# A change to a kernel

A Trainium2 kernel in raw Bass. Each change is traced through the code before it is run; then its result is given, and at the end why.

## The inputs

From the reference program:

~~~python
D_MODEL = 1024
BATCH = 1
SEQ = 256
DEPTH = 2
CHUNK = 128
N_SGU_GROUPS = 8
SGU_WIDTH = D_MODEL
SGU_GROUP = SGU_WIDTH // N_SGU_GROUPS
DIFF_HEAD_DIM = 64
N_DIFF_HEADS = D_MODEL // (2 * DIFF_HEAD_DIM)
DIFF_QK_WIDTH = N_DIFF_HEADS * 2 * DIFF_HEAD_DIM
DIFF_V_WIDTH = N_DIFF_HEADS * 2 * DIFF_HEAD_DIM
Q_BLOCK = 128
ROPE_THETA = 10000.0
N_BRANCH = 2
IN_WIDTH = 2 * SGU_WIDTH + 2 * DIFF_QK_WIDTH + DIFF_V_WIDTH + N_BRANCH * D_MODEL
SPLITS = [SGU_WIDTH, 2 * SGU_WIDTH, 2 * SGU_WIDTH + DIFF_QK_WIDTH,
          2 * SGU_WIDTH + 2 * DIFF_QK_WIDTH,
          2 * SGU_WIDTH + 2 * DIFF_QK_WIDTH + DIFF_V_WIDTH]
D_FF = 2816
ALPHA = (2.0 * DEPTH) ** 0.25
BETA = (8.0 * DEPTH) ** -0.25
LN_EPS = 1e-5
DEPTH_2 = 1
GRID_W = 64
CTX_LEN = 256
NA_HEADS = 8
NA_HEAD_DIM = 64
NA_WIN_ROWS = 8
NA_WIN_COLS = 16
GLA_HEADS = 4
GLA_DK = 64
GLA_DV = 128
GLA_GATE_RANK = 16
GLA_GATE_TAU = 16.0
GLA_LOG_ALPHA_MIN = -1.0
GLA_CHUNK = 64
N_MOD = 6
NORM_EPS = 1e-6
def setup_inputs(seed=0):
    out = dict(first_inputs(seed))
    for name, value in second_inputs(seed + 1).items():
        if name != "x":
            out[name + "_2"] = value
    return out
def setup_inputs(seed=0):
    import zlib
    import numpy as np
    out = dict(_drawn_inputs(seed))
    spreads = {}
    factors = {'gate_b': 8.0,
     'sgu_ln_g': 8.0,
     'sgu_ln_b': 8.0,
     'sgu_b': 8.0,
     'lam': 3.629,
     'diff_ln_g': 8.0,
     'b_mod_2': 2.829,
     'norm1_g_2': 5.413,
     'norm2_g_2': 3.695,
     'na_q_norm_g_2': 8.0,
     'na_k_norm_g_2': 8.0,
     'na_rpb_2': 8.0,
     'gla_norm_g_2': 8.0}
    for name, (base, spread) in spreads.items():
        noise = np.random.default_rng([zlib.crc32(name.encode()), seed]).standard_normal(out[name].shape)
        drawn = base * np.exp(spread * noise) if base else spread * noise
        out[name] = __import__('jax').numpy.asarray(drawn.astype(out[name].dtype))
    for name, factor in factors.items():
        out[name] = (out[name] * factor).astype(out[name].dtype)
    return out
~~~

## The kernel

This version passes the check below. Parts that the changes do not touch are left out, as marked.

~~~python
import math
from contextlib import ExitStack
import numpy as np
import concourse.bass as bass
from concourse import mybir
F32 = mybir.dt.float32
F32R = mybir.dt.float32r
ALU = mybir.AluOpType
ACTF = mybir.ActivationFunctionType
AX = mybir.AxisListType
D = 1024
T = 256
# ... lines 13 to 15 left out
LN_EPS = 1e-5
RMS_EPS = 1e-6
NEG = -1e30
MODS = ({10: (0, 0, 0), 12: (0, 0, 1)}, {10: (1, 3, 0), 12: (1, 3, 1)},
        {6: (2, 5, 0), 8: (2, 5, 1), 12: (2, 6, 0), 14: (2, 6, 1)}, {10: (3, 9, 0), 12: (3, 9, 1)})
# ... lines 21 to 29 stand in the diff
    c = np.zeros((128, C_ALL), np.float32)
    p = np.arange(128)
    c[:, C_ID:C_ID + 128] = np.eye(128)
    c[:, C_CM + 128:C_CM + 256] = np.where(p[None, :] <= p[:, None], 0.0, NEG)
    pos = np.arange(T, dtype=np.float32)
    inv = (np.float32(10000.0) ** (-np.arange(0, 64, 2, dtype=np.float32) / np.float32(64))).astype(np.float32)
# ... lines 36 to 42 stand in the diff
    c[:, C_COSG:C_COSG + T] = np.cos(ang)
    c[:, C_SING:C_SING + T] = np.sin(ang) * np.where(p % 32 < 16, -1.0, 1.0)[:, None]
    c[p ^ 16, C_PERMG + p] = 1.0
    c[:, C_SCAN:C_SCAN + 768] = 1.0
    c[:, [C_SCAN + i for i in (0, 64, 128, 192, 256, 512, 576, 640, 704)]] = 0.0
# ... lines 48 to 57 left out
class Signal:
    def __init__(self, sem):
        self.sem, self.n, self.value = sem, 0, {}
    def did(self, *names, by=1):
        self.n += by
        for name in names:
            self.value[name] = self.n
        return self.sem
# ... lines 66 to 71 left out
class Engine:
    def __init__(self, e):
        self.e, self.past, self.counting = e, {}, isinstance(e, Nobody)
    def wait_ge(self, signal, name):
        value = 1 if self.counting else signal.value[name]
        if self.past.get(signal, 0) < value:
            self.e.wait_ge(signal.sem, value)
            self.past[signal] = value
class Ring:
    def __init__(self, n):
        self.n, self.i, self.freed, self.slot, self.before = n, -1, [()] * n, {}, {}
    def use(self, name, *freed_by):
        self.i = (self.i + 1) % self.n
        self.slot[name], self.before[name] = self.i, self.freed[self.i]
        self.freed[self.i] = freed_by
# ... lines 87 to 233 left out
    at, held, turn = {}, set(), [4]
# ... lines 235 to 237 left out
        at[name] = turn[0] % 8
# ... lines 239 to 244 left out
        held.update(at[name] for name in names)
# ... lines 246 to 288 left out
def program(nc, I, out):
    ctx = ExitStack()
    def sb(stack, name, shape, dt=F32):
        return stack.enter_context(nc.sbuf_tensor(name, list(shape), dt))
    def shifted(stack, name, n):
        room = sb(stack, name, [128, n * T + 64], F32R)
        return lambda by: room[:, by:by + n * T].rearrange("p (k c) -> p k c", k=n)
    def some(stack, name, n, shape, dt=F32):
        return [sb(stack, f"{name}{i}", shape, dt) for i in range(n)]
    def signal(name):
        return Signal(ctx.enter_context(nc.semaphore(name)))
    with ctx:
# ... lines 301 to 305 left out
        CST, ROWS, TAB, GB, CXIN, C2IN, WAIN, NMIN, STORED = [signal("s_" + n) for n in (
            "cst", "rows", "tables", "gb", "ctx", "c2", "wa", "nm", "stored")]
        XIN = [signal(f"s_x{i}") for i in range(2)]
        FIRST = [signal(f"s_first{i}") for i in range(2)]
# ... lines 310 to 320 stand in the diff
        modc = sb(ctx, "modc", [128, 48, 2])
        raw = some(ctx, "raw", 3, [128, 2048])
        whi = some(ctx, "whi", 4, [128, 1024 + 64], F32R)
        wlo = some(ctx, "wlo", 4, [128, 1024 + 64], F32R)
# ... lines 325 to 327 left out
        sel = sb(ctx, "sel", [128, 4])
# ... lines 329 to 338 left out
        ident = cst[:, C_ID:C_ID + 128]
# ... lines 340 to 345 left out
        XTh, XTl, MXh, MXl = room_h(MOVES), room_l(MOVES), room_h(STANDS), room_l(STANDS)
        csa = sb(xst, "csa", [128, C_FIRST - C_SHARED])
        st6 = sb(xst, "st6", [128, 2, 2, 6])
        mv = sb(xst, "mv", [128, 2, 2])
# ... lines 350 to 356 stand in the diff
        with ExitStack() as st:
            ffn1 = ffn_bufs(st, "ffn1")
            sums1 = some(st, "sums1", 2, [128, 512])
        with ExitStack() as st:
            SG = sb(st, "SG", [128, 8, T])
            Q = sb(st, "Q", [128, 8, T])
# ... lines 363 to 369 stand in the diff
            OS = some(st, "OS", 2, [128, 2, 128])
            sv = some(st, "sv", 2, [128, 32])
        V = XTf[:, :, :].rearrange("p k t -> p (k t)").rearrange("p (t c) -> p t c", t=2)
        HAh, HAl, HBh, HBl = HCh[:, :, 0:T], HCl[:, :, 0:T], HCh[:, :, T:512], HCl[:, :, T:512]
# ... lines 374 to 379 left out
        ev = some(xst, "ev", 4, [128, T])
        with ExitStack() as st:
            ffn3 = ffn_bufs(st, "ffn3")
            sums3 = some(st, "sums3", 2, [128, 512])
        xst.close()
        st = ExitStack()
        c2 = sb(st, "c2", [128, C_IN - C_FIRST])
        rb = c2[:, 0:T]
        tmp = some(st, "tmp", 4, [128, T])
        QNT = sb(st, "QNT", [128, 4, T])
        KNT = sb(st, "KNT", [128, 4, 512])
        V2 = sb(st, "V2", [128, 4, 512])
# ... lines 392 to 425 left out
        st.close()
        FFN = [ffn1, ffn1, ffn1, ffn3, ffn4]
        SUMS = [sums1, sums1, sums1, sums3]
        def cc(a, n):
            return c2[:, a - C_FIRST:a - C_FIRST + n]
# ... lines 431 to 440 left out
        def lo_part(n):
            a, b, at = chunks[parts[n][0]][3][parts[n][1]][2:]
            return wlo[n % 4][:, at:at + a * b].rearrange("p (k c) -> p k c", k=a)
        def raw_whole(c):
# ... lines 445 to 459 stand in the diff
        evr = Ring(4)
        for j in (1, 0):
            for k in range(8):
                evr.use((j, k), (XLO, ("two", j, k)))
        ntr = Ring(3)
        for n in range(2):
            ntr.use(("qg", n), (P2, ("rotq", n)))
        for t in range(2):
            ntr.use(("q", t), (TURN, ("q", t)))
        for n in range(2):
            ntr.use(("kg", n), (P2, ("rotk", n)))
        for t in (2, 3):
            ntr.use(("k", t), (TURN, ("k", t)))
        for h in range(4):
            ntr.use(("at", h), (P2, ("at", h)))
        t2r = Ring(4)
        for n in range(2):
            t2r.use(("uq", n), (P2, ("rotq", n)))
        for n in range(2):
            t2r.use(("uk", n), (P2, ("rotk", n)))
        for h in range(4):
            t2r.use(("og", h), (XLO, ("og", h)))
# ... lines 482 to 489 left out
        def chunk_here(q, c, j=None):
            if c:
                q.wait_ge(RAW[c % 3], c)
            else:
                q.wait_ge(FIRST[j], j)
# ... lines 495 to 499 left out
        def part_free(q, n):
            if n >= 4:
                q.wait_ge(MM, ("w", n - 4))
        def ring_free(q, ring, name):
            for signal_, done in ring.before[name]:
                q.wait_ge(signal_, done)
        def first_block_gone(q):
            q.wait_ge(MM, ("vg", 3))
# ... lines 508 to 511 left out
        def linear_attention_gone(q):
# ... lines 513 to 515 left out
            q.wait_ge(SMALL, "o")
            q.wait_ge(A2, ("kn", 3))
        def sync(e):
            q = Engine(e)
            def load(c):
# ... lines 521 to 525 left out
                elif c >= 3:
                    q.wait_ge(MOD, ("whole", c - 3))
                src, nk, width, _ = chunks[c]
                dst = raw[c % 3][:, 0:nk * width].rearrange("p (k c) -> p k c", k=nk)
                e.dma_start(dst, src).then_inc(RAW[c % 3].did(c, by=16), 16)
            def load_first(j):
                src, nk, width, hs = chunks[0]
                dst = raw[0][:, 0:nk * width].rearrange("p (k c) -> p k c", k=nk)
                cs = hs[j][1]
                e.dma_start(dst[:, :, cs], src[:, :, cs]).then_inc(FIRST[j].did(j, by=16), 16)
            def load_bias(h):
                rpb = I["na_rpb_2"]
                for j in range(2):
                    src = bass.AP(rpb.tensor, rpb.offset + h * 465 + (5 - j) * 31 - 48, [[1, 64], [31, 6], [1, 64]])
                    e.dma_start(BT[64 * j:64 * j + 64, h, :, :], src).then_inc(BIAS[h].did(h, by=16), 16)
            def store(c):
                q.wait_ge(A2, ("out", c))
                e.dma_start(out[0, :, c * 256:(c + 1) * 256].rearrange("(t p) c -> p t c", p=128),
                            OUT[:, :, c * 256:(c + 1) * 256]).then_inc(STORED.did(c, by=16), 16)
            e.dma_start(cst[:, :], I["cst"][:, 0:C_SHARED]).then_inc(CST.did(0, by=16), 16)
            for t in range(2):
                e.dma_start(X[:, t, :], I["x"][0, t * 128:(t + 1) * 128, :]).then_inc(XIN[t].did(t, by=16), 16)
# ... lines 548 to 563 left out
            q.wait_ge(STORED, 3)
        def tensor(e):
            q, w = Engine(e), Weights(chunks, parts, whole, on_dve)
            emptied = {b: () for b in range(8)}
            def empty(b):
                for signal_, done in emptied[b]:
                    q.wait_ge(signal_, done)
            def gemm_a(o, X, *names, n=None, nk=8, k0=0, w0=0, nc_=128, first=True, last=True, back=True, ready=None, coming=None):
# ... lines 572 to 574 left out
                if coming:
# ... lines 576 to 586 left out
                    m.then_inc(MM.did(("w", n), *names), 1)
# ... lines 588 to 600 left out
                m.then_inc(MM.did(*names), 1)
            def gemm_b(name, nparts, nk, X, tiles, banks, width, ready=None, tail=4, between=None):
                def product(n, p, ti, t, names):
# ... lines 604 to 618 left out
                    if names:
                        m.then_inc(MM.did(*names), 1)
# ... lines 621 to 636 left out
                    if between and t != tiles[-1]:
                        between()
            def xt(k):
                return XTh[:, k, :], XTl[:, k, :]
            def xt_b(k, t):
# ... lines 642 to 647 stand in the diff
                    empty(b)
                    for j in range(4):
                        k = 4 * c + j
                        m = e.transpose(bank[b][:, j * 128:(j + 1) * 128], X[:, t, k * 128:(k + 1) * 128], ident)
                    m.then_inc(TURN.did(("x", s, t, c)), 1)
# ... lines 653 to 661 left out
            def modulation(g, i):
                b = 7
                q.wait_ge(DMD, ("sums", g))
                q.wait_ge(PST, "sel")
                empty(b)
# ... lines 667 to 675 stand in the diff
                if h == 0:
                    empty(3)
                    q.wait_ge(AMD, ("silu", 1))
                chunk_here(q, c)
# ... lines 680 to 682 left out
                m.then_inc(MOD.did(("whole", c), ("mod", g)), 1)
            def mod_columns(g, b, m):
                q.wait_ge(AMD, ("row", g))
                q.wait_ge(TAB, "cmb")
                for j in range(4):
                    mm = e.matmul(bank[b][:, 2 * j:2 * j + 2], spare[0:m, j * 128:(j + 1) * 128], cmb[0:m, :], start=True, stop=True)
                mm.then_inc(MOD.did(("columns", g)), 1)
# ... lines 690 to 729 left out
            def turn_rows():
                q.wait_ge(ROWS, "rows")
                e.transpose(bank[7][:, 0:128], rows, ident).then_inc(TURN.did("rows"), 1)
                emptied[7] = ((AMD, "cols"),)
            def mixer(l):
                s = 3 * l + 1
                calls = [0]
                def turn_ws():
# ... lines 738 to 740 left out
                    q.wait_ge(PMX, ("ws", l))
                    for b in range(2):
                        empty(b)
                        for j in range(4):
                            m = e.transpose(bank[b][:, j * 128:(j + 1) * 128], ws[:, 4 * b + j, :], ident)
                        m.then_inc(TURN.did(("ws", l, b)), 1)
                        emptied[b] = ((AMX, ("ws", l, b)),)
                ready = x_ready(s)
# ... lines 749 to 768 stand in the diff
                    q.wait_ge(AMX, ("ws", l, 1))
                    empty(b)
                    for g in (2 * g2, 2 * g2 + 1):
                        for t in range(2):
                            o = (g % 2) * 256 + t * 128
                            m = e.matmul(bank[b][:, o:o + 128], V[:, t, g * 128:(g + 1) * 128], wsT[:, g, :], start=True, stop=True)
                    m.then_inc(SMALL.did(("sgu", l, g2)), 1)
                    emptied[b] = ((DMX, ("sg", l, 2 * g2 + 1)),)
                for n in range(8):
                    b = n % 4
# ... lines 779 to 786 stand in the diff
                def scores(h):
                    q.wait_ge(PMX, ("rot", l, 8 + h))
                    for m in range(2):
                        b, r = 4 + m, slice(64 * m, 64 * m + 64)
                        empty(b)
                        e.matmul(bank[b][:, 0:256], Q[r, h, 128:256], K[r, h, :], start=True, stop=True)
                        e.matmul(bank[b][:, 256:384], Q[r, h, 0:128], K[r, h, 0:128], start=True, stop=True).then_inc(
                            SMALL.did(("s", l, h, m)), 1)
                        emptied[b] = ((DAT, ("max", l, h, m)),)
                def turn_p(h):
                    q.wait_ge(DAT, ("p", l, h))
                    empty(6)
                    for j in range(3):
                        m = e.transpose(bank[6][:, j * 128:(j + 1) * 128], P[h % 2][:, 0, j * 128:(j + 1) * 128], ident)
                    m.then_inc(TURN.did(("p", l, h)), 1)
                    emptied[6] = ((AAT, ("p", l, h)),)
                def values(h):
                    A_, hs = AT[h % 2], slice(h * 128, (h + 1) * 128)
                    q.wait_ge(AAT, ("p", l, h))
                    q.wait_ge(AMX, ("val", l, 1, 1))
# ... lines 807 to 812 left out
                def turn_o(h):
# ... lines 814 to 817 left out
                    m.then_inc(TURN.did(("o", l, h)), 1)
# ... lines 819 to 863 left out
            def modulated(j, k2, b):
# ... lines 865 to 869 left out
                m.then_inc(TURN.did(("two", j, k2)), 1)
                emptied[b] = ((D2, ("two", j, 2 * k2 + 1)),)
            def second():
# ... lines 873 to 879 left out
                def between():
# ... lines 881 to 888 left out
                    if calls[0] == 3:
                        for k2 in range(4):
# ... lines 891 to 896 left out
                            m.then_inc(TURN.did(("tf", k2)), 1)
# ... lines 898 to 1155 left out
                def finish(c):
# ... lines 1157 to 1163 left out
                    m.then_inc(TURN.did(("out", c)), 1)
# ... lines 1165 to 1182 left out
            q.wait_ge(DMX, "zero")
            warm(5)
            q.wait_ge(CST, 0)
            for t in range(2):
                q.wait_ge(XIN[t], t)
# ... lines 1188 to 1202 left out
        def scalar(e):
# ... lines 1204 to 1210 left out
            def turn_x(s, t):
                for c in range(2):
                    b = (0, 1, 2, 0)[2 * t + c]
                    q.wait_ge(TURN, ("x", s, t, c))
                    e.activation(XTh[:, 4 * c:4 * c + 4, t * 128:(t + 1) * 128], bank[b][:, :].rearrange("p (k c) -> p k c", k=4),
                                 ACTF.Copy).then_inc(XHI.did(("x", s, t, c)), 1)
            def mod_row(g):
                q.wait_ge(MOD, ("mod", g))
                q.wait_ge(MOD, ("columns", g - 1))
                e.activation(spare[0:2, :], bank[3][0:2, :], ACTF.Copy).then_inc(AMD.did(("row", g)), 1)
            def ffn_up(i, at):
                Hh, _, S, Hf = FFN[i]
                for f in range(0, NF, 2):
# ... lines 1224 to 1226 left out
                    for j in range(2):
# ... lines 1228 to 1230 left out
                        q.wait_ge(MM, ("up", i, k))
# ... lines 1232 to 1238 left out
            def turn_rows():
                q.wait_ge(TURN, "rows")
# ... lines 1241 to 1257 left out
            def mixer(l):
                calls = [0]
                def turn_ws():
                    calls[0] += 1
                    if calls[0] == 5:
                        for b in range(2):
                            q.wait_ge(TURN, ("ws", l, b))
                            e.activation(wsT[:, 4 * b:4 * b + 4, :], bank[b][:, :].rearrange("p (a b) -> p a b", a=4), ACTF.Copy).then_inc(
                                AMX.did(("ws", l, b)), 1)
                w.pass_b(8, 3, turn_ws)
                for t in range(2):
                    if t:
                        w.more(3)
# ... lines 1271 to 1281 stand in the diff
                for n in range(8):
                    w.pass_by(1)
                    q.wait_ge(MM, ("u", l, n))
                    ring_free(q, tm[l], ("g", n))
                    e.activation(mtmp[tm[l].slot["g", n]][:, :], bank[n % 4][:, 0:T], ACTF.Gelu).then_inc(AMX.did(("u", l, n)), 1)
                    if n:
                        high("ha", HAh, n - 1, mtmp[tm[l].slot["g", n - 1]], ("a", l, n - 1))
                high("ha", HAh, 7, mtmp[tm[l].slot["g", 7]], ("a", l, 7))
                w.pass_b(8, 2)
                for t in range(2):
                    if t:
                        w.more(3)
                    q.wait_ge(MM, ("val", l, t))
                    for c in range(2):
                        e.activation(VAL[:, t, c * 512:(c + 1) * 512], bank[4 + 2 * t + c][:, :], ACTF.Copy).then_inc(
                            AMX.did(("val", l, t, c)), 1)
                q.wait_ge(DMX, ("lam", l, 1))
                e.activation(lp[:, 2:4], lp[:, 0:2], ACTF.Exp).then_inc(AMX.did(("lam", l)), 1)
# ... lines 1300 to 1306 left out
                def turn_p(h):
                    q.wait_ge(TURN, ("p", l, h))
                    if h >= 2:
                        q.wait_ge(SMALL, ("o", l, h - 2))
                    e.activation(AT[h % 2][:, :], bank[6][:, 0:384], ACTF.Copy).then_inc(AAT.did(("p", l, h)), 1)
                def squares(h):
                    v = sv[h % 2]
                    q.wait_ge(SMALL, ("o", l, h))
                    if h >= 2:
                        q.wait_ge(TURN, ("o", l, h - 2))
# ... lines 1317 to 1319 left out
                def high_o(h):
                    q.wait_ge(TURN, ("o", l, h))
                    q.wait_ge(DMX, ("dg", l))
                    e.activation(HBh[:, h, :], bank[3][:, 256:512], ACTF.Copy, scale=lamv[:, 1:2]).then_inc(XHI.did(("hb", l, h)), 1)
# ... lines 1324 to 1333 left out
                for n in range(16):
                    w.pass_by(1)
                    q.wait_ge(MM, ("gate", l, n))
                    q.wait_ge(DMX, ("gbh", l))
                    q.wait_ge(DMX, ("sg", l, 7))
                    e.activation(G[:, n, :], bank[n % 3][:, 0:T], ACTF.Tanh, bias=gbh[:, n:n + 1], scale=0.5).then_inc(
# ... lines 1340 to 1358 left out
            def context():
                calls = [0]
                q.wait_ge(CXIN, 0)
# ... lines 1362 to 1368 left out
            def second():
# ... lines 1370 to 1374 left out
                def between():
# ... lines 1376 to 1379 left out
                    if calls[0] == 3:
                        for k2 in range(4):
                            q.wait_ge(TURN, ("tf", k2))
# ... lines 1383 to 1386 left out
                q.wait_ge(MM, ("vg", 0))
                first_block_gone(q)
                for ti, t in enumerate((2, 3, 0, 1)):
                    q.wait_ge(MM, ("vg", ti))
                    e.activation(VG[:, t, :], bank[ti][:, :], ACTF.Copy).then_inc(A2.did(("vg", ti)), 1)
                for n in range(2):
                    w.pass_by(1)
                    q.wait_ge(MM, ("qg", n))
# ... lines 1395 to 1407 left out
                def headturn(name, t, dst, scale):
# ... lines 1409 to 1413 left out
                    e.activation(o, bank[B2["turn" + name, t]][:, :].rearrange("p (j r c) -> p j r c", j=4, r=2), ACTF.Copy,
                                 scale=scale).then_inc(A2.did((name + "n", t)), 1)
# ... lines 1416 to 1600 left out
        def vector(e):
# ... lines 1602 to 1608 left out
            def sum_up(c):
# ... lines 1610 to 1612 left out
                if h == 0 and g:
                    q.wait_ge(MOD, ("columns", BEFORE[g]))
# ... lines 1615 to 1632 left out
            def mod_columns(g, b):
                q.wait_ge(MOD, ("columns", g))
                e.tensor_copy(modc[:, 4 * g:4 * g + 4, :], bank[b][:, 0:8].rearrange("p (a b) -> p a b", b=2)).then_inc(DMD.did(g), 1)
            def ffn_up(i, scale, at):
                Hh, Hl, S, Hf = FFN[i]
                for f in range(0, NF, 2):
# ... lines 1639 to 1641 left out
                    for j in range(2):
# ... lines 1643 to 1648 left out
                        e.scalar_tensor_tensor(Hf[s][:, :], S[s][:, :], scale, bank[b][:, T:2 * T], ALU.mult, ALU.mult).then_inc(
# ... lines 1650 to 1660 left out
            def layernorm(j, g, gbn, turn=True):
                for t in range(2):
                    q.wait_ge(MM, ("down", j // 3 * 2 + j % 3 // 2, t) if j % 3 != 1 else ("out", j // 3, t))
# ... lines 1664 to 1673 left out
                    q.wait_ge(GB, gbn)
# ... lines 1675 to 1686 left out
            def mixer(l):
                w.pass_b(8, 3)
                w.more(3)
                for t in range(2):
                    for c in range(2):
                        q.wait_ge(AMX, ("V", l, t, c))
                        e.bn_stats(st6[:, t, c, :], V[:, t, c * 512:(c + 1) * 512]).then_inc(DMX.did(("stats", l, t, c)), 1)
                    q.wait_ge(DMX, ("stats", l, t, 1))
                    e.bn_aggr(mv[:, t, :], st6[:, t, :, :].rearrange("p a b -> p (a b)")).then_inc(DMX.did(("aggr", l, t)), 1)
                    q.wait_ge(DMX, ("aggr", l, t))
                    e.tensor_scalar(rs[:, t, 0:1], mv[:, t, 1:2], LN_EPS, None, ALU.add).then_inc(DMX.did(("var", l, t)), 1)
                    q.wait_ge(GB, (1, 5)[l])
                    e.scalar_tensor_tensor(V[:, t, :], V[:, t, :], mv[:, t, 0:1], gb[:, 0, :], ALU.subtract, ALU.mult).then_inc(
                        DMX.did(("vg", l, t)), 1)
# ... lines 1701 to 1718 stand in the diff
                    q.wait_ge(SMALL, ("sgu", l, g // 2))
                    e.tensor_tensor(SG[:, g, :].rearrange("p (t c) -> p t c", t=2), o,
                                    bs[:, g, :].unsqueeze(1).broadcast_to([128, 2, 128]), ALU.add).then_inc(DMX.did(("sg", l, g)), 1)
                def low(name, dst, dh, n, src):
                    q.wait_ge(XHI, (name, l, n))
# ... lines 1724 to 1732 stand in the diff
                w.more(3)
                for j in range(2):
                    e.tensor_tensor_reduce(
                        lamt[:, 128 * j:128 * j + 64], lamt[:, 128 * j:128 * j + 64], lamt[:, 128 * j + 64:128 * j + 128],
                        1.0, 0.0, ALU.mult, ALU.add, lp[:, j:j + 1]).then_inc(DMX.did(("lam", l, j)), 1)
                q.wait_ge(AMX, ("lam", l))
                e.scalar_tensor_tensor(lamv[:, 0:1], lp[:, 3:4], -LAM_INIT[l], lp[:, 2:3], ALU.add, ALU.subtract).then_inc(DMX.did(("neglam", l)), 1)
                e.tensor_scalar(lamv[:, 1:2], col(R_DG + l), 1.0 - LAM_INIT[l], None, ALU.mult).then_inc(DMX.did(("dg", l)), 1)
                e.tensor_scalar(gbh[:, :], cols[:, R_GB + 16 * l:R_GB + 16 * l + 16], 0.5, None, ALU.mult).then_inc(DMX.did(("gbh", l)), 1)
                def maxima(h):
                    P_, v = P[h % 2], sv[h % 2]
                    if h >= 2:
                        q.wait_ge(TURN, ("p", l, h - 2))
                    for m in range(2):
                        b = 4 + m
                        q.wait_ge(SMALL, ("s", l, h, m))
                        e.tensor_tensor_reduce(P_[:, m, 0:256], bank[b][:, 0:256], cm, 1.0, -3e38, ALU.add, ALU.max,
                                               v[:, 2 * m:2 * m + 1]).then_inc(DAT.did(), 1)
                        e.tensor_tensor_reduce(P_[:, m, 256:384], bank[b][:, 256:384], cm[:, 128:256], 1.0, -3e38, ALU.add, ALU.max,
# ... lines 1752 to 1754 left out
                def weigh(h):
# ... lines 1756 to 1759 left out
                    q.wait_ge(DMX, ("neglam", l))
# ... lines 1761 to 1792 left out
                for n in range(8):
                    w.pass_by(1)
                    q.wait_ge(MM, ("b0", l, n))
                    q.wait_ge(PMX, ("gate", l, n))
                    e.tensor_tensor(SG[:, n, :], bank[(16 + n) % 3][:, 0:T], G[:, n, :], ALU.mult).then_inc(DMX.did(("b0", l, n)), 1)
                    if 16 + n < len(ATT):
                        attention(16 + n)
                for n in range(8):
                    w.pass_by(1)
                    q.wait_ge(MM, ("b1", l, n))
                    q.wait_ge(PMX, ("gate", l, 8 + n))
                    ring_free(q, tm[l], ("m", n))
                    e.tensor_tensor(mtmp[tm[l].slot["m", n]][:, :], bank[(24 + n) % 3][:, 0:T], G[:, 8 + n, :], ALU.mult).then_inc(
# ... lines 1806 to 1810 left out
            def unit_rows(j, src, t, at):
# ... lines 1812 to 1814 left out
                if j == 0:
                    q.wait_ge(TURN, ("two", 1, 3))
# ... lines 1817 to 1823 left out
            def modulated(j, k2, b):
                q.wait_ge(TURN, ("two", j, k2))
# ... lines 1826 to 1850 left out
            def second():
# ... lines 1852 to 1949 left out
                        e.tensor_tensor(s[:, :].rearrange("p (t c) -> p t c", t=2), bank[B2["at", h]][:, :].rearrange("p (t c) -> p t c", t=2),
                                        gm.unsqueeze(1).broadcast_to([128, 2, 256]), ALU.mult).then_inc(D2.did(("at", h)), 1)
# ... lines 1952 to 2055 left out
                for n in range(8):
                    w.pass_by(1)
                    q.wait_ge(MM, ("wo", n))
                    e.scalar_tensor_tensor(XTf[:, n, :], bank[(32 + n) % 3][:, 0:T], sh[:, 16 + n, 0:1], XTf[:, n, :], ALU.mult,
                                           ALU.add).then_inc(D2.did(("wo", n)), 1)
                q.wait_ge(SMALL, ("sq", 7))
# ... lines 2062 to 2085 left out
                for c in range(4):
                    for k0 in (0, 8, 16):
                        for j in range(2):
                            w.pass_by(1)
                            if k0 == 16:
                                m = 2 * c + j
                                q.wait_ge(MM, ("down2", m))
# ... lines 2093 to 2095 left out
            e.memset(XTf[:, 0:2, :], 0.0).then_inc(DMX.did("zero"), 1)
# ... lines 2097 to 2109 left out
        def gpsimd(e):
# ... lines 2111 to 2117 left out
            def load_gb(n, g, b):
                e.dma_start(gb[:, 0, :], bass.AP(g.tensor, g.offset, [[0, 128], [1, D]])).then_inc(GB.did(by=16), 16)
                e.dma_start(gb[:, 1, :], bass.AP(b.tensor, b.offset, [[0, 128], [1, D]])).then_inc(GB.did(n, by=16), 16)
            def load_rows():
                def row(at, n, src):
                    e.dma_start(rows[at:at + n, :], src.rearrange("(n c) -> n c", c=128)).then_inc(ROWS.did(by=16), 16)
                e.memset(rows, 0.0).then_inc(PST.did("rows"), 1)
                q.wait_ge(PST, "rows")
                e.dma_start(rows[0:32, :], I["gate_b"].rearrange("l b (n c) -> (l b n) c", c=128)).then_inc(ROWS.did(by=16), 16)
                e.dma_start(rows[R_DG:R_DG + 2, :], I["diff_ln_g"]).then_inc(ROWS.did(by=16), 16)
# ... lines 2128 to 2132 left out
                e.dma_start(rows[R_BA:R_BA + 4, :], I["gla_b_alpha_2"][0].rearrange("d (n c) -> (d n) c", c=128)).then_inc(ROWS.did(by=16), 16)
                e.dma_start(rows[R_GN:R_GN + 1, :], I["gla_norm_g_2"]).then_inc(ROWS.did(by=16), 16)
                for j in range(2):
                    e.dma_start(rows[R_NQ:R_NQ + 1, j * 64:j * 64 + 64], I["na_q_norm_g_2"]).then_inc(ROWS.did(by=16), 16)
                    e.dma_start(rows[R_NK:R_NK + 1, j * 64:j * 64 + 64], I["na_k_norm_g_2"]).then_inc(ROWS.did("rows", by=16), 16)
# ... lines 2138 to 2147 left out
            def mixer(l):
                q.wait_ge(DLN, ("y", 3 * l, 1, 1))
                e.dma_start(ws, I["sgu_w"][l].rearrange("g t r -> t g r")).then_inc(MIN[l].did(by=16), 16)
                bsrc, lsrc = I["sgu_b"][l], I["lam"][l]
                e.dma_start(bs, bass.AP(bsrc.tensor, bsrc.offset, [[0, 128], [128, 8], [1, 128]])).then_inc(MIN[l].did(by=16), 16)
                e.dma_start(lamt, bass.AP(lsrc.tensor, lsrc.offset, [[0, 128], [1, 256]])).then_inc(MIN[l].did("in", by=16), 16)
                q.wait_ge(MIN[l], "in")
                e.affine_select(out=ws, in_=ws, compare_op=ALU.is_ge, fill=0.0, base=0, pattern=[[0, 8], [-1, 128]],
                                channel_multiplier=1).then_inc(PMX.did(("ws", l)), 1)
                w.pass_b(8, 3)
                w.more(3)
                for t in range(2):
                    q.wait_ge(DMX, ("var", l, t))
                    e.tensor_tensor(rs[:, t, 1:2], rs[:, t, 0:1], nhalf, ALU.pow).then_inc(PMX.did(("rs", l, t)), 1)
                q.wait_ge(DMX, ("v", l, 1))
# ... lines 2163 to 2182 stand in the diff
                    for kind, h in ATT[slot]:
                        if kind == "N":
                            v = sv[h % 2]
                            q.wait_ge(DAT, ("ms", l, h))
                            e.tensor_tensor(v[:, 24:26], v[:, 22:24], half[:, 0:2], ALU.pow).then_inc(PAT.did(("rs", l, h)), 1)
                for n in range(16):
                    w.pass_by(1)
                    q.wait_ge(AMX, ("gate", l, n))
                    e.tensor_scalar(G[:, n, :], G[:, n, :], 0.5, 0.5, ALU.mult, ALU.add).then_inc(PMX.did(("gate", l, n)), 1)
# ... lines 2192 to 2196 left out
                for n in range(8):
                    w.pass_by(1)
                    s = mtmp[tm[l].slot["m", n]]
                    q.wait_ge(DMX, ("b1", l, n))
                    e.tensor_tensor(s[:, :], s[:, :], SG[:, n, :], ALU.add).then_inc(PMX.did(("m", l, n)), 1)
# ... lines 2202 to 2205 left out
            def second():
# ... lines 2207 to 2211 left out
                e.dma_start(c2[:, :], I["cst"][:, C_FIRST:C_IN]).then_inc(C2IN.did("c2", by=16), 16)
# ... lines 2213 to 2215 left out
                for d in range(2):
                    e.dma_start(SO[16 * d:16 * d + 16, 2 + d, :], I["gla_w_alpha_2"][0, d]).then_inc(WAIN.did("wa", by=16), 16)
                e.dma_start(nm[:, :, :], I["cst"][:, C_IN:C_CMB].rearrange("p (a c) -> p a c", a=2)[:, :, 0:64]).then_inc(NMIN.did("nm", by=16), 16)
                def rotate(name, n, dst):
                    q.wait_ge(D2, ("perm" + name + "c", n))
                    e.tensor_tensor(dst, dst, tmp[t2r.slot["u" + name, n]][:, :], ALU.add).then_inc(P2.did(("rot" + name, n)), 1)
# ... lines 2222 to 2248 left out
                def bias(h):
                    q.wait_ge(NMIN, "nm")
                    q.wait_ge(BIAS[h], h)
# ... lines 2252 to 2260 left out
                    e.tensor_tensor(ATG[:, h, :, :], s4[:, :, 0, :], s4[:, :, 1, :], ALU.add).then_inc(P2.did(("at", h)), 1)
# ... lines 2262 to 2289 left out
            e.memset(sel[:, :], 0.0).then_inc(PST.did("sel0"), 1)
            q.wait_ge(PST, "sel0")
            e.memset(sel[:, 0:1], 1.0).then_inc(PST.did(), 1)
            e.memset(sel[:, 3:4], 1.0).then_inc(PST.did("sel"), 1)
            e.dma_start(csa[:, :], I["cst"][:, C_SHARED:C_FIRST]).then_inc(TAB.did(by=16), 16)
# ... lines 2295 to 2353 left out
~~~

## The check

Each version is built for the chip and then run in the instruction-level simulator with its race detector on. The run must end, and the outputs must be finite and agree with the reference within bounds. A version can fail by a data race, a semaphore race, a deadlock, NaN or inf, wrong values, a read of memory that it has not written, or a refusal by the build. The simulator fills memory that was never written with NaN and refuses most reads of bytes that still belong to an earlier tile. The race detector takes semaphore waits and drains, with what follows from them, as order. Queue order serves between TensorE's matmuls and transposes, except in the row-tile case below; on another engine it does not order a compute instruction's write after an earlier compute instruction's read, whatever the distance. It also counts as data races, when nothing orders them, two engines on one PSUM bank and 32-partition quadrant, reads included; two matmuls from different row tiles of one tiling mode into one bank and quadrant; and two Pool instructions in which different Q7 cores both read or both write the same 16 partitions, the cores being counted from each operand's start partition. A wait on an engine's compute instruction covers its earlier compute instructions. Most reads of SBUF or PSUM bytes last written under another tensor's name are refused, padding included.

## Change 1, to the kernel above

~~~diff
--- before.py
+++ after.py
@@ -21,9 +21,9 @@
 BEFORE = {3: 0, 5: 3, 6: 5, 9: 6}
 LAM_INIT = [0.8 - 0.6 * math.exp(-0.3 * n) for n in range(2)]
 C_ID, C_SHARED, C_CM = 0, 128, 128
-C_COS, C_SIN, C_PERM, C_FIRST = 384, 640, 896, 1024
+C_COS, C_SIN, C_FIRST = 384, 640, 896
 C_COSG, C_SING, C_PERMG, C_SCAN, C_GM, C_IN, C_NEG, C_CMB, C_ALL = (
-    1024, 1280, 1536, 1664, 2432, 2688, 2944, 3200, 3202)
+    896, 1152, 1408, 1536, 2304, 2560, 2816, 3072, 3074)
 R_GB, R_DG, R_C, R_CC, R_N1, R_N2, R_BM, R_BA, R_GN, R_NQ, R_NK, R_ALL = (
     0, 32, 34, 42, 50, 58, 66, 114, 118, 119, 120, 121)
 def constants():
@@ -36,7 +36,6 @@
     ang = (pos[None, :] * inv[(p % 32)][:, None]).astype(np.float32)
     c[:, C_COS:C_COS + T] = np.cos(ang)
     c[:, C_SIN:C_SIN + T] = np.sin(ang) * np.where(p % 64 < 32, -1.0, 1.0)[:, None]
-    c[p ^ 32, C_PERM + p] = 1.0
     fr = (np.float32(10000.0) ** (-np.arange(16, dtype=np.float32) / np.float32(16))).astype(np.float32)
     where = np.where((p % 64 < 32)[:, None], (np.arange(T) // 64)[None, :], (np.arange(T) % 64)[None, :]).astype(np.float32)
     ang = (where * fr[p % 16][:, None]).astype(np.float32)
@@ -310,11 +309,12 @@
         RAW = [signal(f"s_raw{i}") for i in range(3)]
         MIN = [signal(f"s_mixer{i}") for i in range(2)]
         BIAS = [signal(f"s_bias{h}") for h in range(8)]
+        ROT = [signal(f"s_rotary{i}") for i in range(4)]
         MM, TURN, SMALL, MOD = [signal("s_pe_" + n) for n in ("gemm", "turn", "small", "mod")]
         WHI, XHI, AFF, AMX, AAT, AMD, A2 = [signal("s_act_" + n) for n in ("w", "x", "ffn", "mix", "att", "mod", "two")]
         WLO, XLO, DFF, DLN, DMX, DAT, DMD, D2 = [signal("s_dve_" + n) for n in ("w", "x", "ffn", "ln", "mix", "att", "mod", "two")]
         WLP, PST, PLN, PMX, PAT, P2 = [signal("s_pool_" + n) for n in ("w", "start", "ln", "mix", "att", "two")]
-        signals = [CST, ROWS, TAB, GB, CXIN, C2IN, WAIN, NMIN, STORED, *XIN, *FIRST, *RAW, *MIN, *BIAS, MM, TURN, SMALL, MOD,
+        signals = [CST, ROWS, TAB, GB, CXIN, C2IN, WAIN, NMIN, STORED, *XIN, *FIRST, *RAW, *MIN, *BIAS, *ROT, MM, TURN, SMALL, MOD,
                    WHI, XHI, AFF, AMX, AAT, AMD, A2, WLO, XLO, DFF, DLN, DMX, DAT, DMD, D2, WLP, PST, PLN, PMX, PAT, P2]
         bank = [ctx.enter_context(nc.psum_tensor(f"bank{i}", [128, 512], F32)) for i in range(8)]
         cst = sb(ctx, "cst", [128, C_SHARED])
@@ -350,7 +350,7 @@
         rs = sb(xst, "rs", [128, 2, 4])
         gbh = sb(xst, "gbh", [128, 16])
         sb(xst, "gap1", [128, 68])
-        cm, cos, sin, perm = csa[:, 0:256], csa[:, 256:512], csa[:, 512:768], csa[:, 768:896]
+        cm, cos, sin = csa[:, 0:256], csa[:, 256:512], csa[:, 512:768]
         def ffn_bufs(st, name, at=STANDS):
             return (shifted(st, name + "Hh", NF)(at), shifted(st, name + "Hl", NF)(at),
                     some(st, name + "S", 2, [128, T]), some(st, name + "Hf", 2, [128, T]))
@@ -363,7 +363,7 @@
             K = sb(st, "K", [128, 8, T])
             VAL = sb(st, "VAL", [128, 2, D])
             G = sb(st, "G", [128, 16, T])
-            mtmp = some(st, "mtmp", 4, [128, T])
+            mtmp = some(st, "mtmp", 6, [128, T])
             sm = sb(st, "sm", [128, 16])
             P = some(st, "P", 2, [128, 2, 384])
             AT = some(st, "AT", 2, [128, 384])
@@ -445,15 +445,12 @@
             return raw[c % 3][:, 0:2048].rearrange("p (k c) -> p k c", k=4)
         tm = []
         for l in range(2):
-            r = Ring(4)
+            r = Ring(6)
             for n in range(16):
-                r.use(("s", n), (SMALL, ("perm", l, n)), (DMX, ("cos", l, n)))
-                if n:
-                    r.use(("u", n - 1), (PMX, ("rot", l, n - 1)))
+                r.use(("s", n), (ROT[n % 4], ("turned", l, n)), (DMX, ("cos", l, n)))
+                r.use(("u", n), (PMX, ("rot", l, n)))
             for n in range(8):
                 r.use(("g", n), (XLO, ("ha", l, n)))
-                if n == 0:
-                    r.use(("u", 15), (PMX, ("rot", l, 15)))
             for n in range(8):
                 r.use(("m", n), (XLO, ("m", l, n)))
             tm.append(r)
@@ -642,6 +639,8 @@
                 return XTh[:, k, t * 128:(t + 1) * 128], XTl[:, k, t * 128:(t + 1) * 128]
             def mx_b(k, t):
                 return MXh[:, k, t * 128:(t + 1) * 128], MXl[:, k, t * 128:(t + 1) * 128]
+            def settle(b):
+                return e.transpose(bank[b][:, 256:384], ident, ident)
             def turn_x(s, t):
                 for c in range(2):
                     b = (0, 1, 2, 0)[2 * t + c]
@@ -667,9 +666,9 @@
                 for j in range(4):
                     for m in range(2):
                         at = 2 * m if g < 4 else 0
-                        mm = e.matmul(bank[b][:, 2 * j:2 * j + 2], SUMS[i][m][:, j * 128:(j + 1) * 128], sel[:, at:at + 2],
-                                      start=m == 0, stop=m == 1)
-                mm.then_inc(MOD.did(("columns", g)), 1)
+                        e.matmul(bank[b][:, 2 * j:2 * j + 2], SUMS[i][m][:, j * 128:(j + 1) * 128], sel[:, at:at + 2],
+                                 start=m == 0, stop=m == 1)
+                settle(b).then_inc(MOD.did(("columns", g)), 1)
                 emptied[b] = ((DMD, g),)
             def modulation_whole(g, h):
                 c = w.take_whole()
@@ -749,20 +748,13 @@
                 gemm_b(("V", l), 8, 1, xt_b, (0, 1), [[4, 5], [6, 7]], 1024, lambda k, t: ready(k, ts=(t,)), tail=3, between=turn_ws)
                 for b in range(4, 8):
                     emptied[b] = ((AMX, ("V", l, (b - 4) // 2, b % 2)),)
-                def rotate(n):
-                    b = 4 + n % 2
-                    q.wait_ge(AMX, ("qk", l, n))
-                    empty(b)
-                    e.matmul(bank[b][:, 0:T], perm, mtmp[tm[l].slot["s", n]][:, :], start=True, stop=True).then_inc(
-                        SMALL.did(("perm", l, n)), 1)
-                    emptied[b] = ((DMX, ("sin", l, n)),)
+                empty(3)
+                settle(3)
                 for n in range(16):
                     b = n % 4
                     empty(b)
                     gemm_a(bank[b][:, 0:T], xt, ("qk", l, n))
                     emptied[b] = ((AMX, ("qk", l, n)),)
-                    if n:
-                        rotate(n - 1)
                 for g2 in range(4):
                     b = 6 + g2 % 2
                     q.wait_ge(DMX, ("v", l, 1))
@@ -779,8 +771,6 @@
                     empty(b)
                     gemm_a(bank[b][:, 0:T], xt, ("u", l, n))
                     emptied[b] = ((AMX, ("u", l, n)),)
-                    if n == 0:
-                        rotate(15)
                 gemm_b(("val", l), 8, 1, xt_b, (0, 1), [[4, 5], [6, 7]], 1024, tail=2)
                 for b in range(4, 8):
                     emptied[b] = ((AMX, ("val", l, (b - 4) // 2, b % 2)),)
@@ -1271,11 +1261,18 @@
                     q.wait_ge(MM, ("V", l, t))
                     for c in range(2):
                         e.activation(V[:, t, c * 512:(c + 1) * 512], bank[4 + 2 * t + c][:, :], ACTF.Gelu).then_inc(AMX.did(("V", l, t, c)), 1)
+                def turned(n):
+                    ring_free(q, tm[l], ("u", n))
+                    q.wait_ge(AMX, ("qk", l, n))
+                    for p in range(0, 128, 32):
+                        e.dma_start(mtmp[tm[l].slot["u", n]][p:p + 32, :], mtmp[tm[l].slot["s", n]][p ^ 32:(p ^ 32) + 32, :]).then_inc(
+                            ROT[n % 4].did(("turned", l, n), by=16), 16)
                 for n in range(16):
                     w.pass_by(1)
                     q.wait_ge(MM, ("qk", l, n))
                     ring_free(q, tm[l], ("s", n))
                     e.activation(mtmp[tm[l].slot["s", n]][:, :], bank[n % 4][:, 0:T], ACTF.Copy).then_inc(AMX.did(("qk", l, n)), 1)
+                    turned(n)
                 def high(name, dst, n, src, made):
                     q.wait_ge(PMX, made)
                     e.activation(dst[:, n, :], src[:, :], ACTF.Copy).then_inc(XHI.did((name, l, n)), 1)
@@ -1701,18 +1698,22 @@
                     q.wait_ge(PMX, ("rs", l, t))
                     q.wait_ge(DMX, ("vg", l, t))
                     e.scalar_tensor_tensor(V[:, t, :], V[:, t, :], rs[:, t, 1:2], gb[:, 1, :], ALU.mult, ALU.add).then_inc(DMX.did(("v", l, t)), 1)
-                def rotate(n):
-                    b, dst, j, scale = 4 + n % 2, (Q, K)[n // 8], n % 8, (0.125, 1.0)[n // 8]
-                    u = mtmp[tm[l].slot["u", n]]
-                    q.wait_ge(SMALL, ("perm", l, n))
-                    ring_free(q, tm[l], ("u", n))
-                    e.scalar_tensor_tensor(u[:, :], bank[b][:, 0:T], scale, sin, ALU.mult, ALU.mult).then_inc(DMX.did(("sin", l, n)), 1)
+                def times_cos(n):
+                    dst, j, scale = (Q, K)[n // 8], n % 8, (0.125, 1.0)[n // 8]
+                    q.wait_ge(AMX, ("qk", l, n))
                     e.scalar_tensor_tensor(dst[:, j, :], mtmp[tm[l].slot["s", n]][:, :], scale, cos, ALU.mult, ALU.mult).then_inc(
                         DMX.did(("cos", l, n)), 1)
+                def times_sin(n):
+                    u, scale = mtmp[tm[l].slot["u", n]], (0.125, 1.0)[n // 8]
+                    q.wait_ge(ROT[n % 4], ("turned", l, n))
+                    e.scalar_tensor_tensor(u[:, :], u[:, :], scale, sin, ALU.mult, ALU.mult).then_inc(DMX.did(("sin", l, n)), 1)
                 for n in range(16):
                     w.pass_by(1)
                     if n:
-                        rotate(n - 1)
+                        times_cos(n - 1)
+                    if n > 1:
+                        times_sin(n - 2)
+                times_cos(15)
                 q.wait_ge(MIN[l], "in")
                 for g in range(8):
                     o = bank[6 + g // 2 % 2][:, (g % 2) * 256:(g % 2) * 256 + 256].rearrange("p (t c) -> p t c", t=2)
@@ -1724,9 +1725,9 @@
                     e.tensor_tensor(dst[:, n, :], src[:, :], dh[:, n, :].bitcast(F32), ALU.subtract).then_inc(XLO.did((name, l, n)), 1)
                 for n in range(8):
                     w.pass_by(1)
-                    if n == 0:
-                        rotate(15)
-                    else:
+                    if n < 2:
+                        times_sin(14 + n)
+                    if n:
                         low("ha", HAl, HAh, n - 1, mtmp[tm[l].slot["g", n - 1]])
                 low("ha", HAl, HAh, 7, mtmp[tm[l].slot["g", 7]])
                 w.pass_b(8, 2)
@@ -2163,20 +2164,21 @@
                 load_gb((2, 6)[l], I["ln_g"][l, 1], I["ln_b"][l, 1])
                 def rotate(n):
                     dst, j = (Q, K)[n // 8], n % 8
+                    q.wait_ge(DMX, ("sin", l, n))
                     q.wait_ge(DMX, ("cos", l, n))
                     e.tensor_tensor(dst[:, j, :], dst[:, j, :], mtmp[tm[l].slot["u", n]][:, :], ALU.add).then_inc(PMX.did(("rot", l, n)), 1)
                 for n in range(16):
                     w.pass_by(1)
-                    if n:
-                        rotate(n - 1)
+                    if n > 1:
+                        rotate(n - 2)
                 for n in range(8):
                     w.pass_by(1)
                     s = mtmp[tm[l].slot["g", n]]
                     q.wait_ge(AMX, ("u", l, n))
                     q.wait_ge(DMX, ("sg", l, n))
                     e.tensor_tensor(s[:, :], s[:, :], SG[:, n, :], ALU.mult).then_inc(PMX.did(("a", l, n)), 1)
-                    if n == 0:
-                        rotate(15)
+                    if n < 2:
+                        rotate(14 + n)
                 w.pass_b(8, 2)
                 w.more(3)
                 def attention(slot):
~~~

### Trace

**Step 1. The hunks.**
- Constants: `C_PERM` and its matrix go, and `C_FIRST` becomes 896. Later offsets drop by 128, and `csa` loses `perm`.
- Four new semaphores `ROT`. `mtmp` grows from 4 to 6 tiles, and the ring `tm` gets 6 slots with new release signals.
- TensorE: a new `settle(b)` transposes into `bank[b][:, 256:384]`. It is used in `modulation` (bank 7) and before the qk loop (bank 3). `rotate` is removed.
- ScalarE: `turned(n)` issues four SBUF-to-SBUF DMAs from slot s to slot u.
- VectorE: `rotate` splits into `times_cos` and `times_sin`.
- GpSimd: `rotate` also waits on `sin` and lags by 2.

**Step 2. Constants.** `csa` has 896 − 128 = 768 columns, and `sin` is `csa[:, 512:768]`, which fits. `C_IN - C_FIRST` is 2560 − 896 = 1664, equal to the earlier 2688 − 1024. `cc` subtracts `C_FIRST`, so the offsets inside `c2` are unchanged. SBUF grows by 2048 − 512 bytes a partition; the total cannot be formed from the printed lines.

**Step 3. Values.** The old matrix `c[p ^ 32, C_PERM + p] = 1.0` gave out[p] = s[p^32]. The DMA writes u[p:p+32] from s[p^32:(p^32)+32] for p = 0, 32, 64, 96, with sources 32, 0, 96, 64. That is the same permutation. It is a float32 copy on the ACT queue with no cast, and partitions come from dim 0, so it is legal. The four destinations are disjoint.

**Step 4. Ring slots.** s_n takes slot 2n mod 6 and u_n takes (2n+1) mod 6. So s0=0, u0=1, s1=2, u1=3, s2=4, u2=5, s3=0, and s15=0, u15=1. g_n takes (32+n) mod 6: g0..g7 = 2, 3, 4, 5, 0, 1, 2, 3.
- s_n (n ≥ 3) waits on `turned` n−3 and `cos` n−3, its two readers.
- u_n waits on `rot` n−3, and that Pool add followed `sin` n−3.
- g0 follows s13, g1 u13, g2 s14, g3 u14, g4 s15, g5 u15, g6 g0 and g7 g1.

The Gelu's `ring_free(q, tm[l], ("g", n))` applies each of these waits.

**Step 5. Can a `ROT` wait be met by the wrong DMA?** `ROT[0]` counts 64 after n=0, 128 after n=4, and 256 after n=12. All four DMAs carry one name, so the waited value is the total. `turned(4)` is issued after `ring_free` for s3, which waits on `ROT[0]` ≥ 64 on the same queue. That closes the ScalarE side.

VectorE also waits for 64 in `times_sin(0)`. `turned(4)` first waits on `rot` 1, which needs `sin` 1, and that is issued after the wait in `times_sin(0)`. So n=4's increments follow both waits.

Across layers, `turned` 15 is waited for by g4 and by `times_sin(15)`. `turned` 12 is waited for by s15, `turned` 13 by g0 and `turned` 14 by g2, all before layer 1 issues any DMA.

**Step 6. First reads and same-engine order.** The DMA reads s after `q.wait_ge(AMX, ("qk", l, n))`. `times_cos` waits on the same signal. `times_sin` updates u in place after the full `ROT` count. Pool waits on `sin` and `cos` before `dst + u`. The two tiles `mtmp4` and `mtmp5` are first written by the Copy of s2 and the DMAs of u2, whole, before any read.

**Step 7. Deadlock in the qk loop?** ScalarE trip n needs `rot` n−3, which Pool issues in trip n−1. That needs `sin` n−3 from VectorE trip n−1, and `cos` n−3 from trip n−2. `pass_by` is left out, but `part_free` waits on `MM ("w", n - 4)`. A look-ahead in trip n−1 therefore needs at most a gemm near n−1, whose `empty` needs ScalarE's n−5. No cycle forms.

**Step 8. Deadlock in the u loop?** Gelu g0 needs `turned` 13 and `cos` 13, both from the first loop. g1 needs `rot` 13 from Pool trip 15. Pool's `rotate(14)` follows its waits on `u` 0 and `sg` 0, and needs `sin` 14 from VectorE trip 0. `low("ha", 0)` comes after `times_sin(15)` and needs `high` 0, issued after Gelu g1. g3 needs `rot` 14 and g5 needs `rot` 15, both issued by Pool's trip 1. Every wait points backwards.

**Step 9. Waits lost with TensorE's `rotate`.** Its `empty(4)` and `empty(5)` go, along with its `AMX qk` waits. The bank-emptying lines of `gemm_b` are left out. The u gemms wait on `AMX ("qk", l, 12..15)` through `empty(b)`, and those follow the V Gelus on ScalarE, so banks 4–7 are free for `val`. VectorE lost its wait on `SMALL perm` but now waits on `AMX qk`. The `cos` and `sin` tables were loaded for `TAB`, and TensorE's `mod_columns` waits on `TAB "cmb"`. Where that call falls relative to the mixer is not printed, and the old `rotate` printed no `TAB` wait either, so any order comes through TensorE's earlier waits, which both versions inherit via the qk gemm.

The first slots have no ring predecessor. The u0 DMA writes `mtmp1` after the Copy of qk 0, which is slightly earlier than VectorE's old write after `perm` 0. By then the previous stage's TensorE work is complete through `MM qk`, and its other readers fed those gemms.

**Step 10. `settle(7)` in `modulation`.** It follows `empty(b)` and the eight matmuls, and it now carries `columns`. The Trainium skill, "PSUM — Partial Sum Buffer", states that matmuls start and complete in program order. The signal therefore covers the sums, and VectorE reads `bank[b][:, 0:8]` only after the transpose. Columns 256:384 are disjoint from 0:8, and a cleared written-bit leaves the data intact. Every operand starts at partition 0 with K=128, so no other row tile is involved. `turn_rows` uses columns 0:128 and is covered by `empty(7)`.

**Step 11. `empty(3); settle(3)` in the mixer.** Can bank 3 still be in use by another engine? `mod_row` reads `bank[3][0:2, :]` on ScalarE, and `modulation_whole` accumulates there. A transpose between two halves of that group would clear its bits. The call sites are left out. Before the change, gemm n=3 wrote bank 3 after the same `empty(3)` with no modulation printed between, so a group cannot be open there. `emptied[3]` is unchanged over n=0..2, so the wait set is identical. Those gemms only add `empty(0..2)` and the weight waits; the old `rotate(0)` and `rotate(1)` between them also waited on `AMX qk` 0 and 1 and called `empty(4)` and `empty(5)`. Gemm n=3 writes columns 0:256 in queue order after the transpose, and ScalarE reads them after `MM qk 3`.

**Step 12. Weighing.** No printed line gives a race, a cycle or a changed value. The riskiest new access is the DMA write into slot u, closed by `ring_free(q, tm[l], ("u", n))` on `rot` n−3. The next is `settle(3)`, closed by `empty(3)`. The remaining doubt lies in the unprinted SBUF total and the unprinted users of bank 3. The forecast is a pass.

Verdict before the run: it passes the check (chance of passing: 66 in 100).

### Result

The version passed the check. It also gave the right result on a Trainium2 chip.

## Why change 1 passed

A near version failed with a data race:

~~~text
PsumBankConflict: PSUM bank conflict (core 0): DVE READ(bank7) and the earlier PE WRITE(bank7) both use PSUM bank 7, partitions 0-31, and nothing orders them: the earlier instruction is PE instruction #803 and engine DVE is only synchronized with PE instructions through #802.
Prior Instruction I-8957 :  PE Matmult out=[dt.float32@bank7_set+256:[[512, 128], [1, 128]]] in=[dt.float32@cst_set:[[128, 128], [1, 128]], dt.float32@cst_set:[[128, 128], [1, 128]]] start_tensor_calc=True stop_tensor_calc=True is_transpose=True tile_size=(128, 128) tile_position=(0, 0) 
[cut]
~~~

From that version to this one:

~~~diff
--- before.py
+++ after.py
@@ -641,6 +641,5 @@
                 return MXh[:, k, t * 128:(t + 1) * 128], MXl[:, k, t * 128:(t + 1) * 128]
             def settle(b):
-                empty(b)
-                e.transpose(bank[b][:, 256:384], ident, ident)
+                return e.transpose(bank[b][:, 256:384], ident, ident)
             def turn_x(s, t):
                 for c in range(2):
@@ -668,8 +667,7 @@
                     for m in range(2):
                         at = 2 * m if g < 4 else 0
-                        mm = e.matmul(bank[b][:, 2 * j:2 * j + 2], SUMS[i][m][:, j * 128:(j + 1) * 128], sel[:, at:at + 2],
-                                      start=m == 0, stop=m == 1)
-                mm.then_inc(MOD.did(("columns", g)), 1)
-                settle(b)
+                        e.matmul(bank[b][:, 2 * j:2 * j + 2], SUMS[i][m][:, j * 128:(j + 1) * 128], sel[:, at:at + 2],
+                                 start=m == 0, stop=m == 1)
+                settle(b).then_inc(MOD.did(("columns", g)), 1)
                 emptied[b] = ((DMD, g),)
             def modulation_whole(g, h):
@@ -751,4 +749,5 @@
                 for b in range(4, 8):
                     emptied[b] = ((AMX, ("V", l, (b - 4) // 2, b % 2)),)
+                empty(3)
                 settle(3)
                 for n in range(16):
~~~

The most fragile place is the new `settle(b)` in `modulation`, a TensorE write into `bank[b][:, 256:384]` with b = 7, while VectorE's `mod_columns` copies `bank[b][:, 0:8]` after `q.wait_ge(MOD, ("columns", g))`.

In the near version the increment sat on the last matmul (`mm.then_inc(MOD.did(("columns", g)), 1)`) and `settle(b)` came after it. The `empty(b)` inside that `settle` repeated waits already made, since `emptied[b] = ((DMD, g),)` is set afterwards. The message matches: the earlier write is a transpose of `cst` into `bank7_set+256`, PE instruction #803, and DVE is synchronized only through #802. The DVE read is cut from the message and is likely that `tensor_copy`.

The rule comes from the message and from the Trainium skill, "PSUM — Partial Sum Buffer": two engines on one bank and 32-partition quadrant collide even on disjoint columns, with a hardware error and mostly wrong reads. The near version on a chip: not run.

`settle(b).then_inc(MOD.did(("columns", g)), 1)` puts the signal on the transpose, so the copy follows all nine bank 7 writes. The mixer keeps its guard as `empty(3)` before `settle(3)`; a version without it: not run.

The trace in hindsight. The forecast was right, and step 10 decided it: the transpose now carries `columns`, so VectorE reads after it. Its remark "disjoint from 0:8" keeps the transpose from overwriting the sums but gives no protection against the bank conflict; only the signal does. Step 12 ranked the slot-u DMA and `settle(3)` as riskiest and omitted `settle(7)`, where the near version failed.

One inference in step 9 is false: the V Gelus do not leave banks 4–7 free for `val`. Banks 6 and 7 are written again by the `sgu` matmuls and read by VectorE up to `("sg", l, 7)`, which the waits on `AMX ("qk", l, 12..15)` do not cover.

Steps 2, 7, 9 and 11 rested on left-out lines (the SBUF total, `pass_by`, `gemm_b` and the `TAB` order, the users of bank 3), and step 11 also on what the earlier code did. The pass settles them: space fits, no cycle, no race reported.

To carry over. When a TensorE instruction is added to a PSUM bank that another engine reads, check that the signal the reader waits on sits on the last TensorE write into that bank and quadrant before the read, or on a later TensorE compute instruction or drain, or that TensorE waits for the reader before the added write, as `empty(3)` does before `settle(3)`; disjoint columns do not separate the two.
